# A change to a kernel

A Trainium2 kernel in Tile. Each change is traced through the code before it is run; then its result is given, and at the end why.

## The inputs

From the reference program:

~~~python
D_MODEL = 1024
BATCH = 1
SEQ = 1024
DEPTH = 2
N_MIXERS = 2
GDN_HEADS = 8
GDN_HEAD_DIM = 128
GDN_DIM = GDN_HEADS * GDN_HEAD_DIM
GDN_CONV = 4
GDN_CHUNK = 64
S5_DIM = D_MODEL
S5_GROUP = 16
S5_GROUPS = S5_DIM // S5_GROUP
S5_STATE = 64
S5_CHUNK = 128
XA_HEADS = 4
XA_HEAD_DIM = 128
XA_DIM = XA_HEADS * XA_HEAD_DIM
MEM_LEN = 256
D_FF = 4 * D_MODEL
MIX_DIM = GDN_DIM + XA_DIM
GDN_IN = 4 * GDN_DIM + 2 * GDN_HEADS + XA_DIM
S5_IN = S5_DIM + XA_DIM
DN_ALPHA = (2 * DEPTH) ** 0.25
DN_BETA = (8 * DEPTH) ** -0.25
LN_EPS = 1e-5
RMS_EPS = 1e-6
N_GDN_LAYERS = (DEPTH + N_MIXERS - 1) // N_MIXERS
N_S5_LAYERS = DEPTH // N_MIXERS
kernel_name = "hybrid_gdn_s5_memxattn_deepnorm"
~~~

The reference program's inputs, by name, type and shape:

~~~text
x: float32 [1, 1024, 1024]
mem: float32 [1, 256, 1024]
w_kv_mem: float32 [2, 1024, 1024]
w_o: float32 [2, 1536, 1024]
ln1_g: float32 [2, 1024]
ln1_b: float32 [2, 1024]
ln2_g: float32 [2, 1024]
ln2_b: float32 [2, 1024]
mlp_w1: float32 [2, 1024, 4096]
mlp_w2: float32 [2, 4096, 1024]
gdn_w_in: float32 [1, 1024, 4624]
gdn_conv_w: float32 [1, 4, 3072]
gdn_a_log: float32 [1, 8]
gdn_dt_bias: float32 [1, 8]
gdn_norm_g: float32 [1, 128]
s5_w_in: float32 [1, 1024, 1536]
s5_a_re: float32 [1, 64, 64]
s5_a_im: float32 [1, 64, 64]
s5_b_re: float32 [1, 64, 64, 16]
s5_b_im: float32 [1, 64, 64, 16]
s5_c_re: float32 [1, 64, 16, 64]
s5_c_im: float32 [1, 64, 16, 64]
s5_log_dt: float32 [1, 64]
s5_d: float32 [1, 1024]
s5_w_glu: float32 [1, 1024, 1024]
s5_b_glu: float32 [1, 1024]
~~~

## The kernel

This version passes the check below. Parts that the changes do not touch are left out, as marked.

~~~python
import math
from contextlib import ExitStack, contextmanager
import numpy as np
import concourse.bass as bass
import concourse.tile as tile
from concourse import mybir
from concourse.masks import make_identity
F32 = mybir.dt.float32
F32R = mybir.dt.float32r
AF = mybir.ActivationFunctionType
ALU = mybir.AluOpType
AX = mybir.AxisListType
P = 128
T = 1024
D = 1024
KT = D // P
HALF = 512
# ... lines 18 to 20 left out
class Trunk:
    def __init__(self, ctx, tc, a):
# ... lines 23 to 30 left out
        self.sp = ctx.enter_context(tc.tile_pool(name="sp", bufs=1))
        self.ps = ctx.enter_context(tc.tile_pool(name="ps", bufs=1, space=bass.MemoryType.PSUM))
        self.dp = ctx.enter_context(tc.tile_pool(name="dp", bufs=1, space=bass.MemoryType.DRAM))
        self.ident = self.const("ident", [P, P])
# ... lines 35 to 40 left out
        self.half = self.const("half", [P, 4])
# ... lines 42 to 47 left out
    def behind(self, mark):
        traced = self.nc.cur_bb.bb.instructions
        last = traced[-1]
# ... lines 51 to 57 left out
    def piece(self):
        with self.behind(self.pe):
            yield
        self.pe = {e: i for e, i in self.mark().items() if e == mybir.EngineType.PE}
    def const(self, name, shape, dt=F32):
        return self.cp.tile(shape, dt, tag=name, name=name)
    def tile(self, tag, shape, dt=F32, nm="t"):
        self.uid += 1
        return self.sp.tile(shape, dt, tag=tag, name=f"{nm}_{self.uid}", bufs=self.TAGS[tag])
    def psum(self, tag="mm", nm="ps", shape=(P, HALF)):
        self.uid += 1
        return self.ps.tile(list(shape), F32, tag=tag, name=f"{nm}_{self.uid}", bufs=self.BANKS[tag])
    def load_raw(self, src, nm="raw"):
        r = self.tile("raw", [P, 1024], F32, nm)
        self.nc.sync.dma_start(r, src)
        return r
    def load_split(self, src, tag, nm):
        nc = self.nc
        r = self.load_raw(src, nm + "r")
        hi = self.tile(tag, [P, 1024], F32R, nm + "h")
        lo = self.tile(tag, [P, 1024], F32R, nm + "l")
        nc.scalar.copy(hi, r)
        nc.vector.tensor_tensor(lo, r, f32(hi), op=ALU.subtract)
        return hi, lo
# ... lines 82 to 93 left out
    def mm3(self, ps, a, b, start, stop):
        nc = self.nc
        nc.tensor.matmul(ps, a[0], b[0], start=start, stop=False)
        nc.tensor.matmul(ps, a[0], b[1], start=False, stop=False)
        nc.tensor.matmul(ps, a[1], b[0], start=False, stop=stop)
    def new_xT(self):
        return [self.new_half(h) for h in range(2)]
    def new_half(self, h):
        return tuple(self.tile("xT", [P, KT, HALF], F32R, f"xT{p}{h}") for p in "hl")
    def proj_half(self, w, xT, h, nm, banks=("mm",)):
        self.proj += 1
        ps = self.psum(banks[self.proj % len(banks)], nm)
        for k in range(KT):
            t, c = (w[k // 4], k % 4) if isinstance(w, list) else (w, k)
            c = slice(c * P, (c + 1) * P)
            self.mm3(ps, (t[0][:, c], t[1][:, c]), (xT[h][0][:, k, :], xT[h][1][:, k, :]), k == 0, k == KT - 1)
        return ps
    def proj_fm(self, src, xT, evac, nm, banks=("mm",)):
# ... lines 112 to 121 stand in the diff
            ps = self.psum(banks[self.turn % 3], "tm")
            self.turn += 1
            for k in range(n):
# ... lines 125 to 130 stand in the diff
        for s in (g, b):
            t = self.tile("gb", [P, 1024], F32, "gb")
            nc.sync.dma_start(t, s.to_broadcast([P, 1024]))
            out.append(t)
        return out
    def layer_norm(self, y, gb):
# ... lines 137 to 143 left out
        nc.gpsimd.tensor_tensor(mv[:, 3:4], mv[:, 2:3], self.mhalf[:, 0:1], op=ALU.pow)
        nc.vector.scalar_tensor_tensor(y, y, mv[:, 0:1], gb[0], op0=ALU.subtract, op1=ALU.mult)
        nc.vector.scalar_tensor_tensor(y, y, mv[:, 3:4], gb[1], op0=ALU.mult, op1=ALU.add)
    def transpose_x(self, y, tau, xT):
# ... lines 148 to 158 left out
    def hidden(self, hs, j):
        nc = self.nc
        def evac(h, ps):
            nc.scalar.activation(ps, ps, AF.Relu)
            nc.scalar.activation(ps, ps, AF.Square)
            hi = self.tile("h1" if j == 3 and h else "h3", [P, HALF], F32R, "hh")
            lo = self.tile("h1" if j == 3 else "h4", [P, HALF], F32R, "hl")
            nc.scalar.copy(hi, ps)
            nc.vector.tensor_tensor(lo, ps, f32(hi), op=ALU.subtract)
            hs[h] = (hi, lo)
# ... lines 169 to 171 left out
        for tau in (6, 7):
            next(work)
            self.transpose_x(y[tau], tau, xT)
    def mlp_front(self, i, xT, front):
        ws = [self.load_split2(self.a["w1"][i, 0], "h1", "w1"), self.load_split(self.a["w1"][i, 1], "w1", "w1")]
        hk = [[None, None] for _ in ws]
# ... lines 178 to 182 left out
    def mlp(self, i, xT, y, done, side, front):
        nc = self.nc
        blocks = [(2 * n, 2 * n + 1) for n in range(14)] + [(28, 29, 30, 31)]
        for fb, fs in enumerate(blocks):
            last = len(fs) == 4
            load_w2 = lambda j: self.load_split2(self.a["w2"][i, fs[j]], ("h1", "h2", "h2", "h5")[j], "w2")
            wk = [load_w2(0), load_w2(1)]
            if fb == 0:
                ws, hk = front
                for j, w in enumerate(ws):
                    self.hidden(hk[j], j)(1, self.proj_half(w, xT, 1, "w1", self.W1_BANKS))
            else:
                hk = []
# ... lines 196 to 212 left out
    def gdn_consts(self):
        nc = self.nc
        scr = self.tile("scr", [P, 11 * P], F32, "scr")[:, :3 * P + 8 + 13 * 64 + 96]
        masks = [scr[:, n * P:(n + 1) * P] for n in range(3)]
        self.small = [scr[:, 3 * P + 8 + n * 64:3 * P + 8 + (n + 1) * 64] for n in range(13)]
        early = self.tile("h1", [P, 3 * P], F32, "early")
# ... lines 219 to 228 left out
        self.maskneg = mn
        m64 = masks[1]
        nc.gpsimd.memset(m64, 0.0)
        nc.gpsimd.memset(m64[0:32, 32:64], 1.0)
        nc.gpsimd.memset(m64[64:96, 96:128], 1.0)
        m128 = masks[2]
# ... lines 235 to 246 stand in the diff
        ng = self.const("ng", [P, 1])
        nc.sync.dma_start(ng, self.a["ng"])
        nc.gpsimd.tensor_scalar(ng, ng, 0.5, None, op0=ALU.mult)
        self.ng = ng
        self.kdd = self.dp.tile([8, 2, P, 4, P], F32, tag="kdd", name="kdd")
        self.ded = self.dp.tile([8, 2, P, 4, P], F32, tag="ded", name="ded")
        self.ntf = self.dp.tile([8, 2, 2, P, 4, P], F32, tag="ntf", name="ntf")
        self.ntd = self.dp.tile([8, 8, 4, 32, 32], F32, tag="ntd", name="ntd")
        self.t32 = self.dp.tile([2, 8, 8, 4, 32, 32], F32, tag="t32", name="t32")
    def load_xT(self):
        nc = self.nc
        w0 = self.load_split(self.a["w_in"][8], "w1", "wi")
        raw = self.quad(F32, "x") + self.quad(F32, "x")
        for k in range(KT):
            nc.sync.dma_start(raw[k], self.a["xT"][k * P:(k + 1) * P])
        xT = self.new_xT()
# ... lines 263 to 269 left out
    def gdn_load_x(self):
        nc = self.nc
        wba = self.tile("h1", [P, KT * 16], F32, "wba")
        nc.sync.dma_start(wba, self.a["wba"])
        xT, w0 = self.load_xT()
        wt = self.tile("h1", [P, KT, 2, 16], F32R, "wbah")
# ... lines 276 to 278 left out
        ba = self.tile("h1", [P, 8, 16], F32, "ba")
        pt = self.psum("pa", "bat", (P, 8, 32))
# ... lines 281 to 285 left out
            bt = self.tile("h1", [P, HALF], F32, "baT")
# ... lines 287 to 293 left out
    def gates(self, ba):
        nc = self.nc
        G = lambda n: self.small.pop().rearrange("p (t h) -> p t h", t=8)
# ... lines 297 to 303 left out
        V = nc.vector
        beta = G("beta")
        nc.scalar.activation(beta, ba[:, :, 0:8], AF.Exp, scale=-1.0)
        V.tensor_scalar(beta, beta, 1.0, None, op0=ALU.add)
        V.reciprocal(beta, beta)
        tmp = self.tile("h1", [P, 4, 8, 8], F32, "tmp")
# ... lines 310 to 312 left out
        nc.scalar.activation(e, e, AF.Exp, scale=-1.0)
        V.tensor_scalar(z, e, 2.0, None, op0=ALU.add)
        V.reciprocal(z, z)
        V.tensor_tensor(z, e, z, op=ALU.mult)
        V.tensor_tensor(e, z, z, op=ALU.mult)
# ... lines 318 to 321 left out
        V.tensor_tensor(acc, acc, z, op=ALU.mult)
        V.tensor_scalar(u, u, 0.0, None, op0=ALU.max)
        g = self.early[0]
        V.scalar_tensor_tensor(g, acc, 2.0, u, op0=ALU.mult, op1=ALU.add)
        V.tensor_tensor(g, g, al.unsqueeze(1).to_broadcast([P, 8, 8]), op=ALU.mult)
        pc = self.psum("pa", "gc", (P, 8, 8))
# ... lines 328 to 334 stand in the diff
        self.gcd = self.dp.tile([2, 8, 4, P], F32, tag="gcd", name="gcd")
        ph = self.psum("pi", "gct")
        gs = self.tile("h1", [P, P], F32, "gcT")
        gr = self.tile("h1", [P, 2, 8, 4], F32, "gcr")
        V.tensor_copy(gr, gc.rearrange("p (f t) h -> p f h t", f=2))
        nc.tensor.transpose(ph[:64, :P], gr.rearrange("p f h t -> p (f h t)"), self.ident)
        V.tensor_copy(gs[:64], ph[:64, :P])
        nc.sync.dma_start(self.gcd.rearrange("f h t i -> (f h t) i"), gs[:64])
        V.tensor_tensor(wd, gl, gc, op=ALU.subtract)
        nc.scalar.activation(wd, wd, AF.Exp)
# ... lines 345 to 352 stand in the diff
        V = self.nc.vector
        y = self.tile("st", [P, 8], F32, "rs")
        a, t = y[:, 0:4], y[:, 4:8]
        I32 = mybir.dt.int32
        V.tensor_scalar(t.bitcast(I32), x.bitcast(I32), 1, None, op0=ALU.logical_shift_right)
# ... lines 358 to 362 left out
    def conv_silu(self, m, xT, outs, tag, w=None):
        nc = self.nc
        cv = self.tile("gb", [P, T + P], F32, "cv")[:, :3 + T]
        nc.vector.memset(cv[:, 0:3], 0.0)
        def evac(h, ps):
            b = h * HALF
            nc.scalar.copy(cv[:, 3 + b:3 + b + HALF], ps)
            o = outs[h]
            w = self.cw[:, m, :]
            nc.scalar.activation(o, ps, AF.Copy, scale=w[:, 3:4])
            for j in range(3):
                nc.vector.scalar_tensor_tensor(o, cv[:, b + j:b + j + HALF], w[:, j:j + 1], o, op0=ALU.mult, op1=ALU.add)
# ... lines 375 to 381 stand in the diff
        return pb
    def decay(self, h, hf, tag):
# ... lines 384 to 440 stand in the diff
        X = self.tile("h5", [P, HALF], F32, "X1")
        Y = self.tile("h5", [P, HALF], F32, "X2")
        L = X[:, 0:256].rearrange("p (j i) -> p j i", j=16)
        src = self.ntd[h0:h0 + 2].rearrange("h t b j i -> (h t b) j i")
        for d in range(2):
            s = slice(16 * d, 16 * d + 16)
            nc.sync.dma_start(L[64 * d:64 * d + 64], src[:, s, s])
        L8 = X[:, 256:384].rearrange("p (s j i) -> p s j i", s=2, j=8)
        T8 = X[:, 384:512].rearrange("p (s j i) -> p s j i", s=2, j=8)
        for s in range(2):
            G.tensor_copy(L8[:, s], L[:, 8 * s:8 * s + 8, 8 * s:8 * s + 8])
        G.memset(T8, 0.0)
        G.memset(T8.rearrange("p s i c -> p s (i c)")[:, :, 0:64:9], 1.0)
# ... lines 454 to 463 left out
        V.tensor_reduce(Z, wv, axis=AX.X, op=ALU.add)
        T21 = Y[:, 64:128].rearrange("p (i c) -> p i c", i=8)
        V.tensor_tensor(wv, bc(T8[:, 1], 2), bc(Z, 1), op=ALU.mult)
        V.tensor_reduce(T21, wv, axis=AX.X, op=ALU.add)
# ... lines 468 to 492 left out
        def prod(o, a, b):
            for x0 in range(0, 8, 2):
                wv = w.rearrange("p (x y j) -> p x y j", x=2, y=16)
                G.tensor_tensor(wv, a[:, x0:x0 + 2, :].unsqueeze(2).to_broadcast([P, 2, 16, 16]),
                                b.unsqueeze(1).to_broadcast([P, 2, 16, 16]), op=ALU.mult)
                wf = w.rearrange("p (xy j) -> p xy j", j=16)
                for n in (8, 4, 2):
                    G.tensor_tensor(wf[:, :, 0:n], wf[:, :, 0:n], wf[:, :, n:2 * n], op=ALU.add)
                G.tensor_tensor(o[:, x0:x0 + 2, :].rearrange("p x y -> p (x y)"), wf[:, :, 0], wf[:, :, 1], op=ALU.add)
# ... lines 502 to 506 left out
        G.tensor_copy(Tn, Tt.rearrange("p c i -> p i c"))
        for y in range(2):
            q = slice(64 * y, 64 * y + 64)
# ... lines 510 to 530 stand in the diff
                nc.tensor.matmul(ps[:, t, :], a[:, t, :], b[:, t, :], start=True, stop=True)
            return ps
        def plus_i(ps):
            o = self.tile("h4", [P, 4, P], F32, "zi")
            nc.vector.tensor_tensor(o, ps, idb, op=ALU.add)
            return o
        def keep(ps, tag):
# ... lines 538 to 605 stand in the diff
                    pks = self.psum("sc", "ks", (P, P))
# ... lines 607 to 619 stand in the diff
                    S2 = self.tile("S", [P, P], F32, "S")
                    if S is None:
# ... lines 622 to 628 stand in the diff
            V.scalar_tensor_tensor(so, so, 1.0 / P, self.ssq[:, 4 * hf:4 * hf + 4, h], op0=ALU.mult, op1=ALU.add)
            self.rsqrt4(so)
# ... lines 631 to 645 stand in the diff
        mh, ml = [], []
        for c in range(2):
            r = self.load_raw(self.a["memT"][:, c * 1024:(c + 1) * 1024], "mem")
            for q in range(2):
                s = r[:, q * HALF:(q + 1) * HALF]
                hi = self.tile("h2", [P, 2, 256], F32R, "memh")
                lo = self.tile("h2", [P, 2, 256], F32R, "meml")
                nc.scalar.copy(hi.rearrange("p k m -> p (k m)"), s)
                nc.vector.tensor_tensor(lo.rearrange("p k m -> p (k m)"), s, f32(hi.rearrange("p k m -> p (k m)")), op=ALU.subtract)
                mh.append(hi)
                ml.append(lo)
        kv = self.quad(F32R, "kv")
        kh, kl = (x.rearrange("p (h m) -> p h m", h=4) for x in kv[0:2])
        vh, vl = (x.rearrange("p (m d) -> p m d", m=2) for x in kv[2:4])
        for h in range(4):
            w = self.load_split(self.a["wk"][i, h], "w1", "wk")
# ... lines 662 to 682 left out
        for hf in range(2):
# ... lines 684 to 689 left out
    def attend_s(self, q, kv, h, tags, banks):
        nc = self.nc
        kh, kl = kv[:2]
        scale = P ** -0.5
# ... lines 694 to 710 left out
    def attend_t(self, pp, tags):
        nc = self.nc
        pt = []
# ... lines 714 to 725 left out
        ps = self.psum("mm", "pv")
# ... lines 727 to 732 left out
        o = self.tile("h3", [P, 8, 64], F32, "ct")
# ... lines 734 to 741 left out
    def out_proj(self, i, y, done, early):
        nc = self.nc
        order = [(8, 9), (10, 11), (0, 1), (2, 3), (4, 5, 6, 7)]
        for gi, ks in enumerate(order):
            last = len(ks) == 4
            wk, hk = [], []
            for j, k in enumerate(ks):
                if last:
                    tag = (("w1", "w1", "h2", "h2") if early else ("h5", "h2", "w1", "w1"))[j]
                else:
                    tag = "w1" if early and gi % 2 == 0 else ("h1", "h5" if early else "h2")[j]
                if tag == "w1":
                    hi, lo = self.load_split(self.a["w_o"][i, k], "w1", "wo")
                    wk.append([(hi[:, c * HALF:(c + 1) * HALF], lo[:, c * HALF:(c + 1) * HALF]) for c in range(2)])
                else:
                    wk.append(self.load_split2(self.a["w_o"][i, k], tag, "wo"))
            if early or last:
                hq = self.tile("xT", [P, KT, HALF], F32R, "chl")
            for j, k in enumerate(ks):
                r = self.load_raw(self.cat[k * P:(k + 1) * P], "cat")
                hs = []
                for h in range(2):
                    s = r[:, h * HALF:(h + 1) * HALF]
                    if last and h == 0:
                        hi, lo = hq[:, 2 * j, :], hq[:, 2 * j + 1, :]
                    elif early and not last:
                        hi, lo = hq[:, 4 * j + 2 * h, :], hq[:, 4 * j + 2 * h + 1, :]
                    else:
                        hi = self.tile("h3", [P, HALF], F32R, "ch")
                        lo = self.tile("h4", [P, HALF], F32R, "cl")
                    nc.scalar.copy(hi, s)
                    nc.vector.tensor_tensor(lo, s, f32(hi), op=ALU.subtract)
                    hs.append((hi, lo))
# ... lines 775 to 781 stand in the diff
        nc = self.nc
        def add(c, ps):
            o = y[:, c * HALF:(c + 1) * HALF]
            if first:
                nc.vector.scalar_tensor_tensor(o, o, ALPHA, ps, op0=ALU.mult, op1=ALU.add)
            else:
                nc.vector.tensor_tensor(o, ps, o, op=ALU.add)
        return add
# ... lines 790 to 799 left out
        V = nc.vector
        nc.scalar.activation(W[2], W[2], AF.Exp)
        V.tensor_tensor(W[3], W[0], W[2], op=ALU.mult)
        nc.scalar.activation(W[3], W[3], AF.Exp)
        V.tensor_tensor(W[4], W[1], W[2], op=ALU.mult)
        V.tensor_scalar(W[5], W[4], 1.0 / (2 * math.pi), None, op0=ALU.mult)
        V.tensor_scalar(W[5], W[5], 12582912.0, None, op0=ALU.add)
        V.tensor_scalar(W[5], W[5], 12582912.0, None, op0=ALU.subtract)
# ... lines 808 to 814 left out
    def s5_compact(self):
        nc = self.nc
        V, G = nc.vector, nc.gpsimd
# ... lines 818 to 822 left out
        t = self.tile("gb", [P, 14, 64], F32, "s5w")
# ... lines 824 to 828 left out
        tt = lambda o, x, y, op: V.tensor_tensor(o, x, y, op=op)
        M, A_, S_ = ALU.mult, ALU.add, ALU.subtract
        Z = self.tile("scr", [P, 20, 64], F32, "pw")
# ... lines 832 to 868 left out
        V = nc.vector
        a = self.a
        M, A_, S_ = ALU.mult, ALU.add, ALU.subtract
        tt = lambda o, x, y, op: V.tensor_tensor(o, x, y, op=op)
        t = self.tile("gb", [P, 9, 32], F32, "tbw")
# ... lines 874 to 889 left out
    def s5_tables(self, c):
        nc = self.nc
        G = nc.gpsimd
        V = nc.vector
# ... lines 894 to 896 left out
        cs = self.tile("gb", [P, 2, 4, P], F32, "cs")
# ... lines 898 to 914 left out
        for x in range(2):
            for q in range(2):
                for r in range(2):
                    src = ns if x and r else cs[:, x]
# ... lines 919 to 921 left out
        z = self.tile("gb", [P, 8, 112], F32, "zz")
        nc.gpsimd.memset(z, 0.0)
        nc.gpsimd.dma_start(self.zd[:, :, :, 0:112].rearrange("m i g x -> (m i) g x"), z)
    def combine(self, x, y, pr, pi, b, nm, tag="h5"):
# ... lines 926 to 930 left out
        pr, pi = (z.rearrange("p d g -> p g d").unsqueeze(3).to_broadcast([P, 4, n, 16]) for z in (pr, pi))
        eng.tensor_tensor(o, xb, pr, op=ALU.mult)
        eng.tensor_tensor(w, yb, pi, op=ALU.mult)
# ... lines 934 to 937 left out
        V = nc.vector
        M, A_, S_ = ALU.mult, ALU.add, ALU.subtract
        tt = lambda o, x, y, op: V.tensor_tensor(o, x, y, op=op)
        g8 = slice(8 * m, 8 * m + 8)
        co = self.tile("gb", [P, 5, 8, 16], F32, "co")
# ... lines 943 to 957 left out
    def s5_mats(self, m, b, co):
        nc = self.nc
        V = nc.vector
# ... lines 961 to 963 left out
        h1 = self.combine(co[:, 2], co[:, 3], re[:, 0:8, gl], im[:, 0:8, gl], b, "H1")
# ... lines 965 to 982 left out
    def s5_u(self, m, xT):
        nc = self.nc
        u = self.s5t[:, T:2 * T] if m == 1 else self.s5t[:, 0:T]
        def evac(hf, ps):
            nc.scalar.copy(u.rearrange("p (s n) -> p s n", s=8)[:, 4 - 4 * hf:8 - 4 * hf], ps.rearrange("p (s n) -> p s n", s=4)[:, ::-1, :])
# ... lines 988 to 1013 left out
        V = nc.vector
# ... lines 1015 to 1026 left out
            r = self.tile("h1", [P, 4, P], F32, "r")
            t1 = self.tile("h3", [P, 4, P], F32, "t1")
            t2 = self.tile("h3", [P, 4, P], F32, "t2")
# ... lines 1030 to 1049 left out
            zg = self.tile("h3", [P, 4, P], F32, "zg")
# ... lines 1051 to 1054 left out
        o = self.tile("S", [P, 4, 16], F32, "dd")
# ... lines 1056 to 1058 left out
    def glu(self):
# ... lines 1060 to 1065 left out
            r = self.tile("raw", [P, 8, P], F32, "zg")
# ... lines 1067 to 1073 left out
        def evac(m, hf, ps):
            sg = self.tile("h3", [P, HALF], F32, "sig")
            nc.scalar.activation(sg, ps, AF.Sigmoid, bias=bg[:, m:m + 1])
            z = self.tile("h4", [P, HALF], F32, "zz")
            nc.gpsimd.tensor_tensor(z, f32(zT[hf][0][:, m, :]), f32(zT[hf][1][:, m, :]), op=ALU.add)
            nc.vector.tensor_tensor(sg, sg, z, op=ALU.mult)
            nc.sync.dma_start(self.cat[m * P:(m + 1) * P, hf * HALF:(hf + 1) * HALF], sg)
# ... lines 1081 to 1086 left out
        for n, (m, hf) in enumerate(first):
# ... lines 1088 to 1091 left out
        for (m, hf), ps in zip(first, pss):
# ... lines 1093 to 1096 left out
    def memory_heads(self, xT, kv, tags, last):
        q = {}
        banks = ("pi", "pa"), ("pa", "pa")
        def queries(h, hf):
            with self.piece():
                if hf == 0:
                    q[h] = self.attend_q(self.a["w_in"][32 + h], xT, tags), []
                q[h][1].append(next(q[h][0]))
        def scores(h, hf):
            with self.piece():
                return self.attend_s(q[h][1][hf], kv, h, tags, banks[hf])
        queries(0, 0)
        queries(0, 1)
        p = [scores(0, 0)]
        for h in range(4):
            if h == 0:
                p.append(scores(0, 1))
# ... lines 1114 to 1130 stand in the diff
                p.append(scores(h + 1, 1))
    def s5_front(self, xT, kv):
        tags = ("h4", "h4", "h5", "h4", "h5")
        q, p, t, r, loads = {}, {}, {}, {}, {}
        banks = ("pi", "pa"), ("sc", "po")
        def U(m, hf):
            with self.piece():
                if hf == 0:
                    self.us[m % 2] = self.s5_u(m, xT)
                next(self.us[m % 2])
        def Q(h, hf):
            with self.piece():
                if hf == 0:
                    q[h] = self.attend_q(self.a["w_in5"][8 + h], xT, tags), []
                q[h][1].append(next(q[h][0]))
        def S(h, hf):
# ... lines 1147 to 1196 left out
        with self.piece():
            next(g)
        T(3, 1)
        V(3, 0)
        with self.piece():
            next(g)
        V(3, 1)
        for _ in g:
            pass
    def run(self):
# ... lines 1207 to 1210 left out
        nc.sync.dma_start(self.dsk, a["dskT"])
        self.gdn_consts()
        self.s5_scratch()
# ... lines 1214 to 1239 stand in the diff
            self.s5t = self.tile("xT", [P, 4 * T], F32, "s5t")
            self.us = [self.s5_u(m, xT) for m in range(2)]
            for u in self.us:
                next(u)
                yield
        xT = self.mlp_block(0, y, xT, front, self.s5_side, lambda tau: nc.sync.dma_start(self.x2[tau], y[tau]), u_front)
        for u in self.us:
            next(u)
        kv = self.mem_kv(1)
        self.s5_front(xT, kv)
# ... lines 1250 to 1256 stand in the diff
        xT, front = [], []
        def done(tau):
            if tau % 4 == 0:
                xT.append(self.new_half(tau // 4))
            if tau == 0:
                self.gb1 = self.load_gb(self.a["ln1_g"][i:i + 1], self.a["ln1_b"][i:i + 1])
            self.layer_norm(y[tau], self.gb1)
            if tau == 7:
# ... lines 1265 to 1272 stand in the diff
            if tau == 0:
                self.gb2 = self.load_gb(self.a["ln2_g"][i:i + 1], self.a["ln2_b"][i:i + 1])
                if more:
                    new.extend(self.new_xT())
            self.layer_norm(y[tau], self.gb2)
            store(tau)
            if more and tau == 7:
                self.last_x(y, new, more(new))
            elif more and tau < 6:
                self.transpose_x(y[tau], tau, new)
        self.mlp(i, xT, y, done, side, front)
# ... lines 1284 to 1310 left out
    o["wk"] = np.stack([tiles(x["w_kv_mem"][i][:, :512]) for i in range(2)])
# ... lines 1312 to 1314 left out
    o["w1"] = np.stack([tiles(x["mlp_w1"][i]) for i in range(2)])
    o["w2"] = c(x["mlp_w2"].reshape(2, 32, 128, 1024))
    w = x["gdn_w_in"][0]
    o["w_in"] = tiles(np.concatenate([w[:, :4096], w[:, 4112:]], 1))
# ... lines 1319 to 1327 left out
    are, aim = x["s5_a_re"][0].T, x["s5_a_im"][0].T
# ... lines 1329 to 1358 left out
~~~

## The check

Each version is built for the chip and then run in the instruction-level simulator with its race detector on. The run must end, and the outputs must be finite and agree with the reference within bounds. A version can fail by a data race, a semaphore race, a deadlock, NaN or inf, wrong values, a read of memory that it has not written, or a refusal by the build. The simulator fills memory that was never written with NaN and refuses most reads of bytes that still belong to an earlier tile. Tile gives a tile its slot at its first write; tiles of one tag take their slots in the order in which the code first writes them, while other ready work may be reordered; a deadlock over slots is found when the kernel is built. The race detector takes semaphore waits and drains, with what follows from them, as order. Queue order serves between TensorE's matmuls and transposes, except in the row-tile case below; on another engine it does not order a compute instruction's write after an earlier compute instruction's read, whatever the distance. It also counts as data races, when nothing orders them, two engines on one PSUM bank and 32-partition quadrant, reads included; two matmuls from different row tiles of one tiling mode into one bank and quadrant; and two Pool instructions in which different Q7 cores both read or both write the same 16 partitions, the cores being counted from each operand's start partition. A wait on an engine's compute instruction covers its earlier compute instructions. Most reads of SBUF or PSUM bytes last written under another tensor's name are refused, padding included.

## Change 1, to the kernel above

~~~diff
--- before.py
+++ after.py
@@ -112,10 +112,50 @@
         w = src if isinstance(src, tuple) else self.load_split(src, "w1", nm)
         for h in range(2):
             evac(h, self.proj_half(w, xT, h, nm, banks))
+    STEP = 0.68
+    def proj_steps(self, src, xT, evac, nm):
+        w = src if isinstance(src, tuple) else self.load_split(src, "w1", nm)
+        for h in range(2):
+            ps = self.psum("mm", nm)
+            for k in range(KT):
+                c = slice(k * P, (k + 1) * P)
+                self.mm3(ps, (w[0][:, c], w[1][:, c]), (xT[h][0][:, k, :], xT[h][1][:, k, :]), k == 0, k == KT - 1)
+                if k == KT - 1:
+                    evac(h, ps)
+                yield self.STEP
+    def weave(self, main, fill, share):
+        owed = 0.0
+        while True:
+            with self.piece():
+                done = next(main, self) is self
+            if done:
+                return
+            owed += share
+            while owed > 0:
+                with self.piece():
+                    took = next(fill, None)
+                if took is None:
+                    break
+                owed -= took
+    def forced(self, steps):
+        while True:
+            with self.piece():
+                took = next(steps, None)
+            if took is None:
+                return
+            yield took
+    def take(self, steps, us):
+        for took in self.forced(steps):
+            us -= took
+            if us <= 0:
+                return
     def quad(self, dt, nm):
         t = self.tile("xT", [P, 4, 1024], dt, nm)
         return [t[:, n, :] for n in range(4)]
-    def acc_tm(self, tau, hk, wk, add, banks=("pi", "po", "sc")):
+    def acc_tm(self, tau, hk, wk, add):
+        for _ in self.acc_steps(tau, hk, wk, add, ("pi", "po", "sc")):
+            pass
+    def acc_steps(self, tau, hk, wk, add, banks):
         t0 = (tau % 4) * P
         n = len(wk)
         for c in range(2):
@@ -125,6 +165,7 @@
                 hi, lo = hk[k][tau // 4]
                 self.mm3(ps, (hi[:, t0:t0 + P], lo[:, t0:t0 + P]), wk[k][c], k == 0, k == n - 1)
             add(c, ps)
+            yield n * self.STEP
     def load_gb(self, g, b):
         nc = self.nc
         out = []
@@ -235,12 +276,10 @@
         nc.gpsimd.memset(m128, 0.0)
         nc.gpsimd.memset(m128[0:64, 64:128], 1.0)
         self.m64, self.m128 = m64, m128
-        bd = scr[:, 3 * P:3 * P + 4]
-        nc.gpsimd.memset(bd, 0.0)
-        for b in range(4):
-            nc.gpsimd.memset(bd[32 * b:32 * b + 32, b:b + 1], 1.0)
-        self.bdm = bd
         self.early = [early[:, 2 * P + 64 * n:2 * P + 64 * (n + 1)].rearrange("p (t h) -> p t h", t=8) for n in range(2)]
+        self.bds = [self.tile("h4", [P, 4, P], F32, "bd") for _ in range(2)]
+        for o in self.bds:
+            nc.gpsimd.memset(o, 0.0)
         cw = scr[:, 3 * P + 8 + 13 * 64:].rearrange("p (m j) -> p m j", j=4)
         nc.sync.dma_start(cw, self.a["cw"])
         self.cw = cw
@@ -328,7 +367,8 @@
         pl = self.psum("pa", "gl", (P, 8, 8))
         nc.tensor.matmul(pc, self.U, g, start=True, stop=True)
         nc.tensor.matmul(pl, self.ones, g, start=True, stop=True)
-        gc, wd, egl, nec = self.gc, self.wd, self.egl, self.nec = G("gc"), G("wd"), G("egl"), G("nec")
+        gc, wd, egl, nec = G("gc"), G("wd"), G("egl"), G("nec")
+        self.wd, self.egl, self.nec = wd, egl, nec
         gl = self.early[1]
         V.tensor_copy(gc, pc)
         V.tensor_copy(gl, pl)
@@ -345,8 +385,10 @@
         nc.scalar.activation(egl, gl, AF.Exp)
         nc.scalar.activation(nec, gc, AF.Exp)
         V.tensor_scalar(nec, nec, -1.0, None, op0=ALU.mult)
+        ngc = self.ngc = G("ngc")
+        V.tensor_scalar(ngc, gc, -1.0, None, op0=ALU.mult)
         self.beta = beta
-        self.ssk, self.gam, self.ngam, self.kds, self.sk = G("ssk"), G("gam"), G("ngam"), G("kds"), G("sk")
+        self.ssk, self.gam, self.kds, self.sk = G("ssk"), G("gam"), G("kds"), G("sk")
         self.ssq, self.sso = G("ssq"), G("sso")
         self.jk = self.const("jk", [P, P], mybir.dt.bfloat16)
     def rsqrt4(self, x):
@@ -375,7 +417,7 @@
             th = self.tile(tag, [P, HALF], F32, "th")
             nc.scalar.activation(th, o, AF.Tanh, scale=0.5)
             nc.vector.scalar_tensor_tensor(o, th, 1.0, o, op0=ALU.add, op1=ALU.mult)
-        self.proj_fm(w or self.a["w_in"][m], xT, evac, "wi")
+        return self.proj_steps(w or self.a["w_in"][m], xT, evac, "wi")
     def sums(self, h, hf, tag):
         pb = self.tile(tag, [P, 4, P], F32, "gb")
         self.nc.sync.dma_start(pb.rearrange("p t i -> p (t i)"), self.gcd[hf, h:h + 1].rearrange("h t i -> h (t i)").to_broadcast([P, HALF]))
@@ -384,57 +426,55 @@
         nc = self.nc
         pb = self.sums(h, hf, tag)
         d = self.tile(tag, [P, 4, P], F32, "D")
+        nc.vector.tensor_tensor(d, pb, self.maskneg.unsqueeze(1).to_broadcast([P, 4, P]), op=ALU.add)
+        for t in range(4):
+            nc.scalar.activation(d[:, t, :], d[:, t, :], AF.Exp, bias=self.ngc[:, 4 * hf + t, h:h + 1])
+        return d
+    def gdn_keys(self, h, xT, w=None):
+        kT = self.kTs[h % 4]
+        return self.conv_silu(8 + h, xT, [kT[:, :HALF], kT[:, HALF:]], "h1", w)
+    def gdn_keys_out(self, h, hf):
+        nc = self.nc
+        V = nc.vector
+        kT = self.kTs[h % 4]
+        t4 = slice(4 * hf, 4 * hf + 4)
+        d = self.decay(h, hf, "h1")
+        pt = self.psum("pa", "kt", (P, 4, P))
         for t in range(4):
             tt = 4 * hf + t
-            nc.vector.scalar_tensor_tensor(d[:, t, :], pb[:, t, :], self.gc[:, tt, h:h + 1], self.maskneg, op0=ALU.subtract, op1=ALU.min)
-        nc.scalar.activation(d, d, AF.Exp)
+            nc.tensor.transpose(pt[:, t, :], kT[:, tt * P:(tt + 1) * P], self.ident)
+        for t in range(4):
+            tt = 4 * hf + t
+            nc.scalar.activation(self.jk, pt[:, t, :], AF.Square, accum_out=self.ssk[:, tt, h:h + 1])
+        s = lambda x: x[:, t4, h]
+        V.tensor_scalar(s(self.ssk), s(self.ssk), 4e-6, None, op0=ALU.add)
+        V.reciprocal(s(self.gam), s(self.ssk))
+        V.tensor_tensor(s(self.gam), s(self.gam), s(self.beta), op=ALU.mult)
+        V.tensor_tensor(s(self.kds), s(self.gam), s(self.wd), op=ALU.mult)
+        nc.gpsimd.tensor_tensor(s(self.sk), s(self.ssk), self.half[:, 0:4], op=ALU.pow)
+        kd = self.tile("h1", [P, 4, P], F32, "kd")
+        for t in range(4):
+            nc.scalar.activation(kd[:, t, :], pt[:, t, :], AF.Copy, scale=self.kds[:, 4 * hf + t, h:h + 1])
+        nc.sync.dma_start(self.kdd[h, hf], kd)
+        for t in range(4):
+            nc.scalar.activation(d[:, t, :], d[:, t, :], AF.Copy, scale=self.gam[:, 4 * hf + t, h:h + 1])
         nc.scalar.dma_start(self.ded[h, hf], d)
-        return d
-    def gdn_a(self, h, xT, w=None):
-        nc = self.nc
-        V = nc.vector
-        kT = self.kTs[h % 4]
-        self.conv_silu(8 + h, xT, [kT[:, :HALF], kT[:, HALF:]], "h1", w)
-        for hf in range(2):
-            t4 = slice(4 * hf, 4 * hf + 4)
-            pt = self.psum("pa", "kt", (P, 4, P))
-            for t in range(4):
-                tt = 4 * hf + t
-                nc.tensor.transpose(pt[:, t, :], kT[:, tt * P:(tt + 1) * P], self.ident)
-            for t in range(4):
-                tt = 4 * hf + t
-                nc.scalar.activation(self.jk, pt[:, t, :], AF.Square, accum_out=self.ssk[:, tt, h:h + 1])
-            s = lambda x: x[:, t4, h]
-            V.tensor_scalar(s(self.ssk), s(self.ssk), 4e-6, None, op0=ALU.add)
-            V.reciprocal(s(self.gam), s(self.ssk))
-            V.tensor_tensor(s(self.gam), s(self.gam), s(self.beta), op=ALU.mult)
-            V.tensor_scalar(s(self.ngam), s(self.gam), -1.0, None, op0=ALU.mult)
-            V.tensor_tensor(s(self.kds), s(self.gam), s(self.wd), op=ALU.mult)
-            nc.gpsimd.tensor_tensor(s(self.sk), s(self.ssk), self.half[:, 0:4], op=ALU.pow)
-            kd = self.tile("h1", [P, 4, P], F32, "kd")
-            for t in range(4):
-                nc.scalar.activation(kd[:, t, :], pt[:, t, :], AF.Copy, scale=self.kds[:, 4 * hf + t, h:h + 1])
-            nc.sync.dma_start(self.kdd[h, hf], kd)
-            d = self.decay(h, hf, "h1")
-            pq = self.psum("pa", "kk", (P, 4, P))
-            n = self.tile("h1", [P, 4, P], F32, "NT")
-            for t in range(4):
-                tt = 4 * hf + t
-                c = slice(tt * P, (tt + 1) * P)
-                nc.tensor.matmul(pq[:, t, :], kT[:, c], kT[:, c], start=True, stop=True)
-            for t in range(4):
-                tt = 4 * hf + t
-                V.scalar_tensor_tensor(n[:, t, :], pq[:, t, :], self.ngam[:, tt, h:h + 1], d[:, t, :], op0=ALU.mult, op1=ALU.mult)
-            pkd = self.tile("S", [P, 4, 32], F32, "pkd")
-            for b in range(4):
-                q = slice(32 * b, 32 * b + 32)
-                nc.gpsimd.tensor_copy(pkd[q], n[q, :, q])
-            nc.gpsimd.dma_start(self.ntd[h, t4].rearrange("t b j i -> (b j) t i"), pkd)
-            for w, m in enumerate((self.m64, self.m128)):
-                nm = self.tile("h1", [P, 4, P], F32, "nm")
-                nc.gpsimd.tensor_tensor(nm, n, m.unsqueeze(1).to_broadcast([P, 4, P]), op=ALU.mult)
-                nc.gpsimd.dma_start(self.ntf[h, hf, w], nm)
-        return kT
+        pq = self.psum("pa", "kk", (P, 4, P))
+        n = self.tile("h1", [P, 4, P], F32, "NT")
+        for t in range(4):
+            tt = 4 * hf + t
+            c = slice(tt * P, (tt + 1) * P)
+            nc.tensor.matmul(pq[:, t, :], kT[:, c], kT[:, c], start=True, stop=True)
+        V.scalar_tensor_tensor(n, pq, -1.0, d, op0=ALU.mult, op1=ALU.mult)
+        pkd = self.tile("S", [P, 4, 32], F32, "pkd")
+        for b in range(4):
+            q = slice(32 * b, 32 * b + 32)
+            nc.gpsimd.tensor_copy(pkd[q], n[q, :, q])
+        nc.gpsimd.dma_start(self.ntd[h, t4].rearrange("t b j i -> (b j) t i"), pkd)
+        for w, m in enumerate((self.m64, self.m128)):
+            nm = self.tile("h1", [P, 4, P], F32, "nm")
+            nc.gpsimd.tensor_tensor(nm, n, m.unsqueeze(1).to_broadcast([P, 4, P]), op=ALU.mult)
+            nc.gpsimd.dma_start(self.ntf[h, hf, w], nm)
     def gdn_inverse(self, h0):
         nc = self.nc
         V, G = nc.vector, nc.gpsimd
@@ -510,21 +550,14 @@
             nc.gpsimd.dma_start(dst[1][:, 8 * y:8 * y + 8, 16:32], Tt[q])
             nc.gpsimd.dma_start(dst[0][:, 16:32, 8 * y:8 * y + 8], Tn[q])
     def block_diag(self, h, hf, w):
-        nc = self.nc
-        pk = self.tile("S", [P, 4, 32], F32, "pk")
-        nc.sync.dma_start(pk, self.t32[w, h, 4 * hf:4 * hf + 4].rearrange("t b i c -> (b i) t c"))
-        o = self.tile("h4", [P, 4, 4, 32], F32, "bd")
-        nc.vector.tensor_tensor(o, pk.unsqueeze(2).to_broadcast([P, 4, 4, 32]),
-                                self.bdm.unsqueeze(1).unsqueeze(3).to_broadcast([P, 4, 4, 32]), op=ALU.mult)
-        return o.rearrange("p t b c -> p t (b c)")
-    def gdn_invert_tiles(self, h, hf):
+        o = self.bds[w]
+        for b in range(4):
+            q = slice(32 * b, 32 * b + 32)
+            self.nc.sync.dma_start(o[q, :, q], self.t32[w, h, 4 * hf:4 * hf + 4, b].rearrange("t i c -> i t c"))
+        return o
+    def gdn_invert_tiles(self, h):
         nc = self.nc
         idb = self.ident.unsqueeze(1).to_broadcast([P, 4, P])
-        T32, V32 = self.block_diag(h, hf, 0), self.block_diag(h, hf, 1)
-        def masked(w):
-            o = self.tile("h4", [P, 4, P], F32, "nm")
-            nc.sync.dma_start(o, self.ntf[h, hf, w])
-            return o
         def mm4(a, b):
             ps = self.psum("pi", "iv", (P, 4, P))
             for t in range(4):
@@ -538,68 +571,126 @@
             o = self.tile(tag, [P, 4, P], F32, "iv")
             nc.scalar.copy(o, ps)
             return o
-        zi = plus_i(mm4(masked(0), T32))
-        T64 = keep(mm4(V32, zi), "h4")
-        V64 = keep(mm4(zi, V32), "h4")
-        zi2 = plus_i(mm4(masked(1), T64))
-        return keep(mm4(zi2, V64), "h3")
-    def gdn_b(self, h, xT, kT):
+        def masked(hf, w):
+            o = self.tile("h4", [P, 4, P], F32, "nm")
+            nc.sync.dma_start(o, self.ntf[h, hf, w])
+            return o
+        out = self.TT[h] = []
+        for hf in range(2):
+            nm = masked(hf, 0)
+            T32, V32 = self.block_diag(h, hf, 0), self.block_diag(h, hf, 1)
+            zi = plus_i(mm4(nm, T32))
+            yield 0.8
+            T64 = keep(mm4(V32, zi), "h4")
+            yield 0.8
+            V64 = keep(mm4(zi, V32), "h4")
+            nm = masked(hf, 1)
+            yield 0.8
+            zi = plus_i(mm4(nm, T64))
+            yield 0.8
+            out.append(keep(mm4(zi, V64), "h3"))
+            yield 0.8
+    def gdn_queries_out(self, h, hf):
         nc = self.nc
         V = nc.vector
-        qT = [self.tile("h2", [P, HALF], F32, "qT") for _ in range(2)]
-        self.conv_silu(h, xT, qT, "h2")
-        qe = []
-        at, vs = (x.rearrange("p (t c) -> p t c", t=8) for x in self.mix[2 * (h % 2):2 * (h % 2) + 2])
-        for hf in range(2):
-            pt = self.psum("pa", "qt", (P, 4, P))
-            for t in range(4):
-                nc.tensor.transpose(pt[:, t, :], qT[hf][:, t * P:(t + 1) * P], self.ident)
-            for t in range(4):
-                nc.scalar.activation(self.jk, pt[:, t, :], AF.Square, accum_out=self.ssq[:, 4 * hf + t, h:h + 1])
-            d = self.tile("h2", [P, 4, P], F32, "Dq")
-            nc.sync.dma_start(d, self.ded[h, hf])
-            pb = self.sums(h, hf, "h2")
-            e = pb.rearrange("p t i -> p (t i)")
-            nc.scalar.activation(e, e, AF.Exp)
-            V.tensor_tensor(e, e, qT[hf], op=ALU.mult)
-            qe.append(e)
-            pq = self.psum("pa", "qk", (P, 4, P))
-            for t in range(4):
-                tt = 4 * hf + t
-                nc.tensor.matmul(pq[:, t, :], kT[:, tt * P:(tt + 1) * P], qT[hf][:, t * P:(t + 1) * P], start=True, stop=True)
-            for t in range(4):
-                tt = 4 * hf + t
-                V.scalar_tensor_tensor(at[:, tt, :], pq[:, t, :], self.gam[:, tt, h:h + 1], d[:, t, :], op0=ALU.mult, op1=ALU.mult)
-        V.tensor_scalar(self.ssq[:, :, h], self.ssq[:, :, h], 5.12e-4, 5.12e-4 * 4e-6, op0=ALU.mult, op1=ALU.add)
-        vT = [self.tile("h2", [P, HALF], F32, "vT") for _ in range(2)]
-        self.conv_silu(16 + h, xT, vT, "h2")
-        for hf in range(2):
-            pt = self.psum("pa", "vt", (P, 4, P))
-            for t in range(4):
-                nc.tensor.transpose(pt[:, t, :], vT[hf][:, t * P:(t + 1) * P], self.ident)
-            for t in range(4):
-                nc.scalar.activation(vs[:, 4 * hf + t, :], pt[:, t, :], AF.Copy, scale=self.sk[:, 4 * hf + t, h:h + 1])
-        zs = []
+        qT, kT = self.qT[h], self.kTs[h % 4]
+        at = self.mix[2 * (h % 2)].rearrange("p (t c) -> p t c", t=8)
+        pt = self.psum("pa", "qt", (P, 4, P))
+        for t in range(4):
+            nc.tensor.transpose(pt[:, t, :], qT[hf][:, t * P:(t + 1) * P], self.ident)
+        for t in range(4):
+            nc.scalar.activation(self.jk, pt[:, t, :], AF.Square, accum_out=self.ssq[:, 4 * hf + t, h:h + 1])
+        sq = self.ssq[:, 4 * hf:4 * hf + 4, h]
+        V.tensor_scalar(sq, sq, 5.12e-4, 5.12e-4 * 4e-6, op0=ALU.mult, op1=ALU.add)
+        d = self.tile("h2", [P, 4, P], F32, "Dq")
+        nc.sync.dma_start(d, self.ded[h, hf])
+        pb = self.sums(h, hf, "h2")
+        e = pb.rearrange("p t i -> p (t i)")
+        nc.scalar.activation(e, e, AF.Exp)
+        V.tensor_tensor(e, e, qT[hf], op=ALU.mult)
+        self.qe[h].append(e)
+        pq = self.psum("pa", "qk", (P, 4, P))
+        for t in range(4):
+            tt = 4 * hf + t
+            nc.tensor.matmul(pq[:, t, :], kT[:, tt * P:(tt + 1) * P], qT[hf][:, t * P:(t + 1) * P], start=True, stop=True)
+        V.tensor_tensor(at[:, 4 * hf:4 * hf + 4, :], pq, d, op=ALU.mult)
+    def gdn_values_out(self, h, hf):
+        nc = self.nc
+        vT = self.vT[h]
+        vs = self.mix[2 * (h % 2) + 1].rearrange("p (t c) -> p t c", t=8)
+        pt = self.psum("pa", "vt", (P, 4, P))
+        for t in range(4):
+            nc.tensor.transpose(pt[:, t, :], vT[hf][:, t * P:(t + 1) * P], self.ident)
+        for t in range(4):
+            nc.scalar.activation(vs[:, 4 * hf + t, :], pt[:, t, :], AF.Copy, scale=self.sk[:, 4 * hf + t, h:h + 1])
+    def gdn_gate(self, h, xT):
+        nc = self.nc
+        self.zs[h] = []
         def evac(hf, ps):
             th = self.tile("h2", [P, HALF], F32, "thz")
             nc.scalar.activation(th, ps, AF.Tanh, scale=0.5)
             zc = self.tile("h2", [P, HALF], F32, "zc")
             nc.scalar.copy(zc, ps)
-            V.scalar_tensor_tensor(th, th, 1.0, zc, op0=ALU.add, op1=ALU.mult)
-            zs.append(th)
-        self.proj_fm(self.a["w_in"][24 + h], xT, evac, "wz")
-        S = None
-        ons = []
-        TT = [self.gdn_invert_tiles(h, hf) for hf in range(2)]
+            nc.vector.scalar_tensor_tensor(th, th, 1.0, zc, op0=ALU.add, op1=ALU.mult)
+            self.zs[h].append(th)
+        return self.proj_steps(self.a["w_in"][24 + h], xT, evac, "wz")
+    def gdn_projections(self, h, xT):
+        half = lambda x: (next(x) for _ in range(KT))
+        more = h + 2 < 8
+        if more:
+            keys = self.gdn_keys(h + 2, xT)
+            yield from half(keys)
+            yield from half(keys)
+        self.qT[h] = [self.tile("h2", [P, HALF], F32, "qT") for _ in range(2)]
+        self.qe[h] = []
+        queries = self.conv_silu(h, xT, self.qT[h], "h2")
+        for hf in range(2):
+            yield from half(queries)
+            if more:
+                self.gdn_keys_out(h + 2, hf)
+                yield 1.2
+        if more and h % 2:
+            self.gdn_inverse(h + 1)
+        self.vT[h] = [self.tile("h2", [P, HALF], F32, "vT") for _ in range(2)]
+        values = self.conv_silu(16 + h, xT, self.vT[h], "h2")
+        for hf in range(2):
+            yield from half(values)
+            self.gdn_queries_out(h, hf)
+            yield 1.2
+        gate = self.gdn_gate(h, xT)
+        for hf in range(2):
+            yield from half(gate)
+            self.gdn_values_out(h, hf)
+            yield 0.4
+    def gdn_fill(self, h, xT, wait=0.0):
+        steps, inv = self.gdn_projections(h, xT), self.gdn_invert_tiles(h)
+        total = 49.0 if h + 2 < 8 else 35.6
+        each = (total - wait) / 10.5
+        passed = 0.0
+        due = wait + 0.5 * each
+        for took in steps:
+            yield took
+            passed += took
+            if passed >= due:
+                due += each
+                took = next(inv, None)
+                if took is not None:
+                    yield took
+        yield from inv
+    def gdn_recur(self, h):
+        nc = self.nc
+        V = nc.vector
+        kT, TT, qe = self.kTs[h % 4], self.TT.pop(h), self.qe.pop(h)
+        at, vs = (x.rearrange("p (t c) -> p t c", t=8) for x in self.mix[2 * (h % 2):2 * (h % 2) + 2])
         kd = [self.tile("h3", [P, 4, P], F32, "kdl") for _ in range(2)]
         for hf in range(2):
             nc.sync.dma_start(kd[hf], self.kdd[h, hf])
+        S = None
         for hf in range(2):
-            po = self.psum("po", "po", (P, 4, P))
+            po = self.psum(("po", "pa")[hf], "po", (P, 4, P))
             for t in range(4):
                 tt = 4 * hf + t
                 c = slice(tt * P, (tt + 1) * P)
-                cl = slice(t * P, (t + 1) * P)
                 if S is None:
                     R = vs[:, tt, :]
                 else:
@@ -607,13 +698,13 @@
                     nc.tensor.matmul(pks, kT[:, c], S, start=True, stop=True)
                     R = self.tile("S", [P, P], F32, "R")
                     V.scalar_tensor_tensor(R, pks, self.nec[:, tt, h:h + 1], vs[:, tt, :], op0=ALU.mult, op1=ALU.add)
+                    nc.tensor.matmul(po[:, t, :], qe[hf][:, t * P:(t + 1) * P], S, start=True, stop=False)
+                    yield
                 pe = self.psum("sc", "pe", (P, P))
                 nc.tensor.matmul(pe, TT[hf][:, t, :], R, start=True, stop=True)
                 e = self.tile("S", [P, P], F32, "e")
                 nc.scalar.copy(e, pe)
-                if S is not None:
-                    nc.tensor.matmul(po[:, t, :], qe[hf][:, cl], S, start=True, stop=False)
-                nc.tensor.matmul(po[:, t, :], at[:, tt, :], e, start=S is None, stop=True)
+                yield
                 if tt < 7:
                     pS = self.psum("sc", "pS", (P, P))
                     nc.tensor.matmul(pS, kd[hf][:, t, :], e, start=True, stop=True)
@@ -622,7 +713,12 @@
                         V.tensor_copy(S2, pS)
                     else:
                         V.scalar_tensor_tensor(S2, S, self.egl[:, tt, h:h + 1], pS, op0=ALU.mult, op1=ALU.add)
-                    S = S2
+                nc.tensor.matmul(po[:, t, :], at[:, tt, :], e, start=S is None, stop=True)
+                S = S2
+                if tt in (1, 5):
+                    self.gdn_out_last()
+                if t < 3:
+                    yield
             so = self.sso[:, 4 * hf:4 * hf + 4, h]
             for t in range(4):
                 nc.scalar.activation(self.jk, po[:, t, :], AF.Square, accum_out=self.sso[:, 4 * hf + t, h:h + 1])
@@ -631,15 +727,18 @@
             on = self.tile("h3", [P, 4, P], F32, "on")
             for t in range(4):
                 nc.scalar.activation(on[:, t, :], po[:, t, :], AF.Copy, scale=self.sso[:, 4 * hf + t, h:h + 1])
-            ons.append(on)
-        for hf in range(2):
-            on = ons[hf]
-            pt = self.psum("po", "ot", (P, 4, P))
+            self.outs.append((h, hf, on))
+            yield
+    def gdn_out_last(self):
+        nc = self.nc
+        while self.outs:
+            h, hf, on = self.outs.pop()
+            pt = self.psum(("po", "pa")[1 - hf], "ot", (P, 4, P))
             for t in range(4):
                 nc.tensor.transpose(pt[:, t, :], on[:, t, :], self.ident)
             oT = self.tile("h3", [P, 8, 64], F32, "oT")
-            V.scalar_tensor_tensor(oT.rearrange("p s n -> p n s"), pt.rearrange("p t (n s) -> p (t n) s", s=8), self.ng,
-                                   zs[hf].rearrange("p (n s) -> p n s", s=8), op0=ALU.mult, op1=ALU.mult)
+            nc.vector.scalar_tensor_tensor(oT.rearrange("p s n -> p n s"), pt.rearrange("p t (n s) -> p (t n) s", s=8), self.ng,
+                                           self.zs[h][hf].rearrange("p (n s) -> p n s", s=8), op0=ALU.mult, op1=ALU.mult)
             nc.sync.dma_start(self.cat[h * P:(h + 1) * P].rearrange("d (s n) -> d s n", s=8)[:, :, 64 * hf:64 * hf + 64], oT)
     def mem_kv(self, i):
         nc = self.nc
@@ -775,7 +874,7 @@
                 hk.append(hs)
             for tau in range(8):
                 banks = ("mm", "mm", "pa") if early and not last else ("pi", "po", "sc")
-                self.acc_tm(tau, hk, wk, self.adder(y[tau], gi == 0), banks)
+                yield from self.acc_steps(tau, hk, wk, self.adder(y[tau], gi == 0), banks)
                 if last:
                     done(tau)
     def adder(self, y, first):
@@ -1114,17 +1213,21 @@
             if h < 3:
                 queries(h + 1, 0)
             else:
-                last()
+                self.take(last, 5.4)
             with self.piece():
                 ta = self.attend_t(p[0], tags)
             if h < 3:
                 queries(h + 1, 1)
+            else:
+                self.take(last, 4.0)
             with self.piece():
                 tb = self.attend_t(p[1], tags)
             with self.piece():
                 self.attend_v(ta, kv, h, 0, True)
             if h < 3:
                 p = [scores(h + 1, 0)]
+            else:
+                self.take(last, 3.3)
             with self.piece():
                 self.attend_v(tb, kv, h, 1, True)
             if h < 3:
@@ -1214,26 +1317,33 @@
         self.cat = d("cat0", [1536, T])
         xT, w0 = self.gdn_load_x()
         self.kTs = self.quad(F32, "kT")
-        keys = {}
-        def keys_of(h, w=None):
-            if h < 8:
-                keys[h] = self.gdn_a(h, xT, w)
-        tags = ("h4", "h3", "h2", "h2", "h2")
-        keys_of(0, w0)
-        keys_of(1)
+        self.TT, self.qT, self.qe, self.vT, self.zs, self.outs = {}, {}, {}, {}, {}, []
+        for h in range(2):
+            for _ in self.gdn_keys(h, xT, (w0, None)[h]):
+                pass
+            for hf in range(2):
+                self.gdn_keys_out(h, hf)
         self.gdn_inverse(0)
         kv = self.mem_kv(0)
-        self.memory_heads(xT, kv, tags, lambda: keys_of(2))
+        tags = ("h4", "h3", "h2", "h2", "h2")
+        fill = self.gdn_fill(0, xT, 30.0)
+        self.memory_heads(xT, kv, tags, fill)
         self.mix = self.quad(F32, "mix")
-        for h in range(8):
-            self.gdn_b(h, xT, keys.pop(h))
-            keys_of(h + 3)
-            if h % 2 and h < 7:
-                self.gdn_inverse(h + 1)
+        self.take(fill, 1e9)
+        for h in range(7):
+            fill = self.gdn_fill(h + 1, xT)
+            self.weave(self.gdn_recur(h), fill, 2.75 if h < 5 else 1.95)
+            self.take(fill, 1e9)
         y = self.quad(F32, "y") + self.quad(F32, "y")
         for tau in range(8):
             nc.sync.dma_start(y[tau], a["x"].rearrange("(n s) d -> s n d", s=8)[tau])
-        xT, front = self.block_end(0, y)
+        steps, xT, front = self.block_end(0, y)
+        self.weave(self.gdn_recur(7), steps, 2.5)
+        self.take(steps, 8.0)
+        with self.piece():
+            self.gdn_out_last()
+        for _ in steps:
+            pass
         self.x2 = d("x2", [8, P, T])
         self.cat = d("cat1", [1536, T])
         def u_front(xT):
@@ -1250,7 +1360,9 @@
         y = self.quad(F32, "y") + self.quad(F32, "y")
         for tau in range(8):
             nc.sync.dma_start(y[tau], self.x2[tau])
-        xT, front = self.block_end(1, y)
+        steps, xT, front = self.block_end(1, y)
+        for _ in steps:
+            pass
         out = a["out"].rearrange("(n s) d -> s n d", s=8)
         self.mlp_block(1, y, xT, front, None, lambda tau: nc.sync.dma_start(out[tau], y[tau]), None)
     def block_end(self, i, y):
@@ -1265,8 +1377,7 @@
                 self.last_x(y, xT, self.mlp_front(i, xT, front))
             elif tau < 6:
                 self.transpose_x(y[tau], tau, xT)
-        self.out_proj(i, y, done, i == 0)
-        return xT, front
+        return self.out_proj(i, y, done, i == 0), xT, front
     def mlp_block(self, i, y, xT, front, side, store, more):
         new = []
         def done(tau):
~~~

### Trace

1. Hunks in order.
   - `proj_steps`, `weave`, `forced`, `take`: projections become generators, with tag `mm` for PSUM and `w1` for weights. `acc_steps` now yields.
   - `gdn_consts`: `bdm` goes. Two zeroed `bds` tiles take `h4` slots.
   - `gates`: `gc` is no longer kept, and `ngc` comes in while `ngam` goes.
   - `conv_silu` returns a generator. `decay` becomes add plus Exp with a bias.
   - `gdn_keys`/`gdn_keys_out`: `d` is scaled by `gam` before it goes to `ded`. `NT` is made in one instruction.
   - `block_diag`: DMAs go into `bds`. `gdn_invert_tiles` yields between products on `pi`.
   - `gdn_queries_out`, `gdn_values_out`, `gdn_gate`, `gdn_projections`, `gdn_fill`: tags `h2`, `pa`, `mm`.
   - `gdn_recur`: `po` tiles alternate between tags `po` and `pa`. `gdn_out_last` takes its bank with `[1 - hf]`.
   - `out_proj`, `memory_heads`, `run`, `block_end`: driven by generators.

2. Does `self.small` run out? The list holds 13. Among the printed names, `ngam` leaves and `ngc` enters, so the number of pops does not change. The order of pops moves, but every tile is written before its first read (`ngc` right after `nec`). Closed.

3. Does `decay` keep its values? Before: min(pb - gc, maskneg), then Exp. Now: exp(pb + maskneg - gc), with the bias `self.ngc[:, 4*hf+t, h:h+1]`, a [P,1] SBUF operand, legal on ScalarE. With 0 where kept and a strongly negative number elsewhere the two agree, since gc falls along the chunk. The value of `maskneg` is in left-out lines, so that part stays unshown.

4. Is `gam` applied once? Before, N = pq * (-gam) * D and at = pq * gam * D. Now `d` is scaled in place by `gam` per partition, `n = pq * -1 * d`, and `ded` carries gam * D, so `at = pq * d`. Each gets one `gam`. `V.scalar_tensor_tensor(n, pq, -1.0, d...)` has a single PSUM tensor. Closed.

5. `block_diag`: are off-diagonal bytes written? `memset(o, 0.0)` covers both tiles, and the DMAs touch only `o[q, :, q]` for b = 0..3, each with 32 partitions, 4 tiles and 32 columns. The source `"t i c -> i t c"` has the same shape. The second half's DMA overwrites the block after the first half's matmuls; Tile tracks this write after read. Closed.

6. Buffers of neighbouring heads. Fill for h+1 writes `kTs[(h+3) % 4]` while recursion h reads `kTs[h % 4]`: for h=0, 3 against 0; for h=3, 2 against 3; for h=4, 3 against 0. `mix` alternates by parity: fill h+1 writes the other pair. `self.mix` is made after `memory_heads`. Is it needed earlier? The takes there are 5.4, 4.0 and 3.3: 8, 6 and 5 steps of 0.68. That is 16 key steps and 3 query steps, well before `gdn_queries_out`. The inverse is held back by `wait` = 30. Closed.

7. `take` leaves a loop over `forced(steps)`. Only the wrapper closes; `steps` is advanced by plain `next` and survives. `S = S2` at tt = 7 uses the old S2, which exists. Closed.

8. Accumulation in the output bank: `matmul(po[:, t, :], qe..., start=True, stop=False)`, later the `at` product with start False. Could another start clear the bits in between? The PSUM page says `first_mm` clears the whole bank's bits on the written quadrants. Within this tile the groups follow one another per t, and fill uses other tiles, hence other banks. Closed.

9. Which bank does the delayed transpose take? The recursion opens `po = self.psum(("po", "pa")[hf], ...)`: hf=0 in `po`, hf=1 in `pa`. `gdn_out_last` runs at tt = 1 and 5 and takes `("po", "pa")[1 - hf]` for the stored hf.
   - h=0, tt=1: `outs` is empty.
   - h=0, tt=5: `outs` = [(0, 0)]. The open output tile is in `pa`, and `pt` gets `("po","pa")[1]` = `pa`. A second `pa` bank is needed. The bank is available if `pa` has two, as `("pa", "pa")` for scores suggests; fill keeps no `pa` tile over a yield.
   - h=1, tt=1: `outs` = [(0, 1)]. The open output tile is hf=0, in `po`, already written at tt=0 and tt=1. `pt` gets `("po","pa")[0]` = `po`.
   So both times the transpose picks the tag of the open tile, not the one just released.

10. Can h=1, tt=1 proceed? The open `po` tile is released only after the Square and Copy activations that follow tt=3. These read `po[:, 2, :]` and `po[:, 3, :]`, written by matmuls traced after the transposes of `pt`. With one bank under `po`, the first transpose into `pt` waits for that release.

11. Could those matmuls be scheduled ahead of the transposes? Each main step runs in `with self.piece()`, which puts the block `behind(self.pe)` and then sets `self.pe` to the last PE instruction. At tt=1, `self.gdn_out_last()` comes after the `at` product and right before `if t < 3: yield`, so the last PE instruction of that piece is the fourth transpose into `pt`. Every PE instruction of the next pieces, those of tt=2 and tt=3 included, stands behind it. The chain closes: transpose waits for the slot, slot waits for the release, release waits for the tt=2 and tt=3 matmuls, and these wait for the transpose. Part of `behind`'s body is left out, but its use fits this ordering.

12. How many banks has `po`? `BANKS` is left out. PSUM has 8 banks for five tags: `mm`, `pa`, `pi`, `po`, `sc`. The code uses `("mm", "mm", "pa")`, `("pa", "pa")` and a fast chain of three `sc` tiles per step. Two each for `mm`, `pa` and `sc` leave one for `pi` and one for `po`. The new alternation of the output tile between `po` and `pa` also makes sense only if `po` alone cannot hold two. One bank is thus the likely reading; two would let this place through.

13. Remaining places. `memory_heads`: a fill projection leaves an `mm` tile open while `attend_v` takes another, which two banks carry. For `h2`, `h3` and `h4`, the longer lives of `qe`, `zs`, `TT` and `bds` rest on `TAGS`, left out. At h=7, `out_proj` uses `mm` and `pa` until its last group, and `gdn_out_last` for (7, 1) comes after the weave, when `po` is no longer open.

14. Weighing. Values, shapes and operand rules close where printed. The one concrete cycle is at head 1, tt=1, with `[1 - hf]` sending the transpose to the tag of the still accumulating tile. It would be found when the kernel is built, before any value is compared. The doubt is the unseen count of `po`. The forecast is a deadlock over the PSUM slot.

Verdict before the run: it deadlocks (chance of passing: 13 in 100).

### Result

The version deadlocked.

~~~text
DeadlockException: Deadlock detected!
Tile y_1342_7226 (needed by I-7228, InstDMACopy from kernel.py::1339) is waiting for a slot of tag 'xT' of pool 'sp' (bufs=6); all of that tag's slots are held by kT_28_276, mix_288_1787, xTh0_11_132, xTh1_13_134, xTl0_12_133, xTl1_14_135.
Tile cv_591_3447 (needed by I-3448, InstMemset from kernel.py::408) is waiting for a slot of tag 'gb' of pool 'sp' (bufs=2); all of that tag's slots are held by cv_517_3067, cv_542_3194.
Tile wih_593_3451 (needed by I-3453, InstTensorCopy from kernel.py::79) is waiting for a slot of tag 'w1' of pool 'sp' (bufs=4); all of that tag's slots are held by wih_519_3071, wih_544_3198, wil_520_3072, wil_545_3199.
Tile wir_663_3790 (needed by I-3791, InstDMACopy from kernel.py::72) is waiting for a slot of tag 'raw' of pool 'sp' (bufs=2); all of that tag's slots are held by wir_592_3449, wzr_626_3622.
Tile ot_537_3170 (needed by I-3171, InstMatmult from kernel.py::738) is waiting for a slot of tag 'po' of pool 'ps' (bufs=1); all of that tag's slots are held by po_514_3062.
If the tiles on a line above must be live at the same time, raise bufs= for their tag or give some of them another tag.
  line 1466, in kernel: with tile.TileContext(nc) as tc, ExitStack() as ctx:
~~~

## Trying a fix

Steps 9 to 11 found it: `ot_537` is `pt` at head 1, tt = 1, and `po_514` is the open output tile holding the only `po` slot (bufs=1). The repair sends each transpose to the tag its own half has vacated: `[hf]`, not `[1 - hf]`.

~~~diff
--- before.py
+++ after.py
@@ -734,5 +734,5 @@
         while self.outs:
             h, hf, on = self.outs.pop()
-            pt = self.psum(("po", "pa")[1 - hf], "ot", (P, 4, P))
+            pt = self.psum(("po", "pa")[hf], "ot", (P, 4, P))
             for t in range(4):
                 nc.tensor.transpose(pt[:, t, :], on[:, t, :], self.ident)
~~~

At tt = 5 the stored half is 0 and the open tile is in `pa`, so the transpose takes the vacated `po`. At tt = 1 of the next head it takes `pa` while `po` is open. After head 7 it takes `pa`, which `out_proj` uses only briefly. The risk is a later fault hidden by the deadlock: the slot counts of `h2`, `h3` and `h4` are left out, and no value has been compared yet. A pass is still likelier. Chance of passing: 82 in 100.

The patched version passed the check.

The pass confirms that sending the transpose to tag `[hf]` breaks the ring, and that no later fault the check can find was hidden behind it; the patched version was not run on a chip. The patch cures the fault for the check. It adds no order and gives up no part of the change: each transpose still runs late, inside the next stretch of the recursion or, for the last one of head 7, between the steps of `out_proj`. No other printed place shows the same slip.

## Why change 1 failed

The deciding rule comes from the message and the code: a tag with one slot admits no second live tile, so a new tile may not precede, in its engine's order, work that the open tile's release needs. Before the change, `gdn_b` asked for its `ot` tiles in `po` only after both output tiles had been read out by their Square and Copy activations.

On a chip. The build stops while the instructions are being ordered, so no program exists and nothing reaches a chip.

The trace in hindsight. Steps 9 to 11 decided it: tag by stored half, release after tt=3, PE order through `piece`. Step 12 guessed one `po` bank from the left-out `BANKS`; the message settles that count, while those for `mm`, `pa`, `sc` and `pi` stay unprinted. Step 11 rested partly on the left-out body of `behind`, and step 3 on the hidden value of `maskneg`. The pass of the patched version supports the closed steps on values and buffers, since it differs from the failing one only in this tag, and it settles the doubt of step 13 about `TAGS`.

To carry over. When a step that takes a tile is moved inside a pipelined loop, write out for each call which tiles of its tag are still open and whether a slot is left. If none is left, check whether the release it waits for needs work ordered behind the new tile.
